# A change to a kernel

A Trainium2 kernel in raw Bass. Each change is traced through the code before it is run; then its result is given, and at the end why.

## The inputs

From the reference program:

~~~python
D_MODEL = 2048
BATCH = 1
SEQ = 512
DEPTH = 1
DEC_BATCH = 1
DEC_SEQ = 64
PAST_LEN = 128
CHUNK = 64
N_MIXERS = 4
D_MIX = D_MODEL
GROUP_W = D_MIX // N_MIXERS
SSM_HEAD_DIM = 64
SSM_HEADS = GROUP_W // SSM_HEAD_DIM
SSM_GROUPS = 2
SSM_STATE = 128
SSM_CONV = 4
SSM_CONV_DIM = GROUP_W + 2 * SSM_GROUPS * SSM_STATE
HGRN_HEAD_DIM = 128
HGRN_HEADS = GROUP_W // HGRN_HEAD_DIM
HGRN_F_FLOOR = 1e-30
FOX_HEAD_DIM = 64
FOX_HEADS = GROUP_W // FOX_HEAD_DIM
FOX_Q_BLOCK = 128
FOX_F_BIAS_INIT = 2.0
LRU_BLOCKS = 4
LRU_BLOCK_W = GROUP_W // LRU_BLOCKS
LRU_CONV = 4
LRU_C = 8.0
D_FF = -(-8 * D_MODEL // (3 * 256)) * 256
EPS = 1e-6
IN_WIDTHS = (GROUP_W, SSM_CONV_DIM, SSM_HEADS,
             GROUP_W, GROUP_W, GROUP_W, GROUP_W,
             GROUP_W, GROUP_W, GROUP_W, FOX_HEADS, GROUP_W,
             GROUP_W, GROUP_W)
D_IN = sum(IN_WIDTHS)
kernel_name = 'hybrid_ssd_hgrn2_fox_rglru_stream_step'
~~~

The reference program's inputs, by name, type and shape:

~~~text
x_prompt: float32 [1, 512, 2048]
x_sample: float32 [1, 64, 2048]
cache_fox_k: float32 [1, 1, 128, 8, 64]
cache_fox_v: float32 [1, 1, 128, 8, 64]
cache_fox_logf: float32 [1, 1, 128, 8]
state_ssm_conv: float32 [1, 1, 3, 1024]
state_ssm: float32 [1, 1, 8, 128, 64]
state_hgrn: float32 [1, 1, 4, 128, 128]
state_lru_conv: float32 [1, 1, 3, 512]
state_lru: float32 [1, 1, 512]
ln1: float32 [1, 2048]
ln2: float32 [1, 2048]
w_in: float32 [1, 2048, 6672]
w_out: float32 [1, 2048, 2048]
ssm_conv_w: float32 [1, 4, 1024]
ssm_conv_b: float32 [1, 1024]
ssm_dt_bias: float32 [1, 8]
ssm_a_log: float32 [1, 8]
ssm_d: float32 [1, 8]
ssm_norm: float32 [1, 512]
hgrn_lb_logits: float32 [1, 512]
hgrn_norm: float32 [1, 512]
fox_q_norm: float32 [1, 64]
fox_k_norm: float32 [1, 64]
fox_f_bias: float32 [1, 8]
lru_conv_w: float32 [1, 4, 512]
lru_conv_b: float32 [1, 512]
lru_w_r: float32 [1, 4, 128, 128]
lru_b_r: float32 [1, 512]
lru_w_i: float32 [1, 4, 128, 128]
lru_b_i: float32 [1, 512]
lru_lambda: float32 [1, 512]
w_gate: float32 [1, 2048, 5632]
w_up: float32 [1, 2048, 5632]
w_down: float32 [1, 5632, 2048]
~~~

## The kernel

This version passes the check below. Parts that the changes do not touch are left out, as marked.

~~~python
from contextlib import ExitStack
import concourse.bass as bass
from concourse import mybir
ACT = mybir.ActivationFunctionType
ALU = mybir.AluOpType
AX = mybir.AxisListType
F32 = mybir.dt.float32
F32R = mybir.dt.float32r
I8 = mybir.dt.int8
P = 128
D = 2048
KT = D // P
NP_TOK, NS_TOK = 512, 64
TOK = NP_TOK + NS_TOK
# ... lines 15 to 20 left out
CHUNKS = [(c * P, P) for c in range(4)] + [(NP_TOK, NS_TOK)]
# ... lines 22 to 33 left out
R_LN1, R_LN2, R_SCW, R_SCB, R_SCS, R_SNORM, R_HNORM, R_LB, R_LCW, R_LCB = (
# ... lines 35 to 86 left out
    for part, n, after in lru:
# ... lines 88 to 98 left out
N2 = KT
# ... lines 100 to 116 left out
PLAIN = ((0, 0, 0, True), (1, 1, 0, False), (2, 0, 3, True), (3, 1, 3, False),
# ... lines 118 to 138 left out
def window_of(u):
    t = u - UG
    inside = [m for m, f in enumerate(FIRST) if f <= t < f + UD]
# ... lines 142 to 151 left out
WOUT_SUMS = [(k, (0, 1)) for k in range(N2 - 2)] + [(k, (t,)) for t in range(2) for k in (N2 - 2, N2 - 1)]
# ... lines 153 to 164 left out
def hybrid_layer(nc, a, o):
# ... lines 166 to 168 left out
    with ctx:
        def fixed(name, shape, dt=F32):
            return ctx.enter_context(nc.sbuf_tensor(name, shape, dt))
        ident = fixed("ident", [P, P])
        ones = fixed("ones", [P, P])
        pcol = fixed("pcol", [P, 192])
        const = fixed("const", [P, 4])
        eps_col, zeros3 = const[:, 0:1], const[:, 1:4]
        def at(offset, name, shape, dt=F32):
            with ExitStack() as stack:
                if offset:
                    stack.enter_context(nc.sbuf_tensor(f"below_{name}", [P, offset // 4], F32))
                return stack.enter_context(nc.sbuf_tensor(name, shape, dt))
        h_hi = at(86016, "h_hi", [P, KT, TOK], F32R)
        h_lo = at(122880, "h_lo", [P, KT, TOK], F32R)
        raw = [at(159744 + i * 8192, f"raw{i}", [P, 16 * P]) for i in range(2)]
        w_hi = [at(176128 + i * 4096, f"w_hi{i}", [P, 8 * P], F32R) for i in range(RING)]
        w_lo = [at(192512 + i * 4096, f"w_lo{i}", [P, 8 * P], F32R) for i in range(RING)]
        with ExitStack() as r0:
# ... lines 188 to 199 stand in the diff
                return r1.enter_context(nc.sbuf_tensor(name, shape, dt))
            for par in range(2):
                for k in range(2, 6):
# ... lines 203 to 228 left out
            with nc.sbuf_tensor("scratch", [P, 7872], F32) as scratch:
                pass
            with nc.sbuf_tensor("fox_scratch", [P, 5824], F32), nc.sbuf_tensor("fx_ch", [P, 2, 704], F32R) as fx_chs:
                fx_ch = [fx_chs[:, i, :] for i in range(2)]
        y32 = at(0, "y32", [P, KT, TOK])
# ... lines 234 to 238 left out
        def x_tile(k):
            q = B11 if k < 8 else B21
            return xq[:, q:q + 2, k % 8, :]
# ... lines 242 to 321 left out
        pair = [ctx.enter_context(nc.psum_tensor(f"pair{i}", [P, 1024], F32)) for i in range(4)]
        def banks(t, n=HT):
            return t[:, :].rearrange("p (b n) -> p b n", b=2)[:, :, 0:n]
        def two(ap):
            return ap.rearrange("p (b n) -> p b n", b=2)
# ... lines 327 to 330 left out
        xT_dram = nc.dram_tensor("xT_spill", [KT, P, TOK], F32, kind="Internal").ap()
        glu_dram = nc.dram_tensor("glu_spill", [UG // 2, 2, P, 7, HT], F32, kind="Internal").ap()
        mixed_dram = nc.dram_tensor("mixed_spill", [KT, P, TOK], F32, kind="Internal").ap()
        S = {}
        for name in """
# ... lines 336 to 342 stand in the diff
        sd_conv sd_silu sd_tr sd_btok sd_vx sd_cb_psum sd_cbm sd_kv sd_state sd_bc_psum sd_bc_copied sd_argd sd_expd sd_attd
        sd_o sd_yv sd_sqd sd_stat sd_rstd sd_out
        hg_f hg_ln hg_cumd hg_ec hg_karg hg_kexp hg_kdd hg_tr hg_tok hg_diag hg_att0 hg_zarg hg_zexp hg_zd hg_lvl hg_lvld hg_kv
# ... lines 346 to 348 left out
        """.split():
            S[name] = ctx.enter_context(nc.semaphore(name))
        for name in """
        y_loaded xT_loaded0 xT_loaded first_done x2_done x2_squared x2_summed x2_spilled0 x2_spilled1
# ... lines 353 to 355 left out
        """.split():
            S[name] = ctx.enter_context(nc.semaphore(name))
        block = ctx.enter_context(nc.Block())
# ... lines 359 to 361 left out
            def tell(self, ins, name):
                self.count[name] = self.count.get(name, 0) + 1
                ins.then_inc(S[name], 1)
            def mark(self, ins, name):
                self.tell(ins, name)
                self.eng.wait_ge(S[name], self.count[name])
            def step(self, ins):
                self.mark(ins, self.step_name)
        @block.sync
        def _(sp):
            def load_vectors():
                def prow(r, n):
                    return prow0[r:r + n, :] if r < P else prow1[r - P:r - P + n, :]
                sp.wait_ge(S["prow_zeroed"], 1)
                for name, r, n in (("ln1", R_LN1, 16), ("ln2", R_LN2, 16), ("ssm_conv_b", R_SCB, 8),
                                   ("ssm_norm", R_SNORM, 4), ("hgrn_norm", R_HNORM, 4), ("hgrn_lb_logits", R_LB, 4),
                                   ("lru_conv_b", R_LCB, 4), ("lru_b_r", R_BR, 4), ("lru_b_i", R_BI, 4),
                                   ("lru_lambda", R_LAM, 4)):
                    sp.dma_start(prow(r, n), a[name][0].rearrange("(n p) -> n p", p=P)).then_inc(S["prow_loaded"], 16)
                sp.dma_start(prow(R_H0, 4), a["state_lru"][0, 0].rearrange("(n p) -> n p", p=P)
                             ).then_inc(S["prow_loaded"], 16)
                for name, r, j, n in (("ssm_conv_w", R_SCW, 4, 8), ("lru_conv_w", R_LCW, 4, 4)):
                    sp.dma_start(prow(r, j * n), a[name][0].rearrange("j (n p) -> (j n) p", p=P)
                                 ).then_inc(S["prow_loaded"], 16)
                for name, r, j, n in (("state_ssm_conv", R_SCS, 3, 8), ("state_lru_conv", R_LCS, 3, 4)):
                    sp.dma_start(prow(r, j * n), a[name][0, 0].rearrange("j (n p) -> (j n) p", p=P)
                                 ).then_inc(S["prow_loaded"], 16)
                for name, r in (("fox_q_norm", R_QN), ("fox_k_norm", R_KN)):
# ... lines 390 to 399 stand in the diff
                    sp.wait_ge(S["lo_done"], 2 * n - 2)
                dst = raw[n % 2][:, :].rearrange("p (k c) -> p k c", c=P)
                if kind == "small":
# ... lines 403 to 413 left out
                if n == 1:
                    sp.wait_ge(S["xt_copied"], 20)
                    for q in range(4):
                        sp.dma_start(xT_dram[4 * q:4 * q + 4].rearrange("k p t -> p k t"), xT0[:, 4 * q:4 * q + 4, :]
                                     ).then_inc(S["xt_spilled"], 16)
# ... lines 419 to 426 left out
            def load_unit(u):
                loaded = S[f"f_raw{u % 2}_loaded"]
                if u < UG:
                    dst = f_raw[u % 2][:, :].rearrange("p (k i c) -> p k i c", i=2, c=P)
                    for i, w in enumerate((w_gate, w_up)):
# ... lines 432 to 442 left out
            def spill_x(n):
# ... lines 444 to 446 left out
                sp.dma_start(to, x_tile(k)[:, half[0]:half[-1] + 1, :]).then_inc(
                    S["xt_spilled" if k < 8 else f"x2_spilled{int(half == (1,))}"], 16)
# ... lines 449 to 461 left out
            def load_x(n):
# ... lines 463 to 465 left out
                sp.dma_start(x_back[:, :, :].rearrange("p (k t) n -> p k (t n)", k=2),
                             xT_dram[2 * v:2 * v + 2].rearrange("k p t -> p k t")).then_inc(S["xT_loaded"], 16)
# ... lines 468 to 471 left out
            for q in range(4):
                if q == 1:
                    load_w_out(N1 + 2)
                for t in range(2):
                    sp.dma_start(xq[:, (B11 if q < 2 else B21) + t, 4 * (q % 2):4 * (q % 2) + 4, :],
                                 xT_dram[4 * q:4 * q + 4, :, t * HT:(t + 1) * HT].rearrange("k p n -> p k n")
                                 ).then_inc(S["xT_loaded" if q else "xT_loaded0"], 16)
            load_w_out(N1 + 3)
            sp.wait_ge(S["norm_lo"], KT)
            load_unit(0)
            for n in range(N1 + 4, N1 + N2):
                load_w_out(n)
                spill_x(n - N1 - 4)
            for n in range(N2 - 4, len(WOUT_SUMS)):
                spill_x(n)
            sp.wait_ge(S["half_used"], 2 * (N1 + N2))
# ... lines 488 to 509 left out
        def _(pool):
# ... lines 511 to 514 left out
            own.mark(pool.affine_select(out=ident[:, :], in_=ones[:, :], compare_op=ALU.is_equal, fill=0.0, base=0,
                                        pattern=[[-1, P]], channel_multiplier=1), "ident_made")
            def lo_half(u):
                value, at = u if isinstance(u, tuple) else (u, u)
                pool.wait_ge(S["hi_done"], value + 1)
                src, hi, lo = raw_half(at)
# ... lines 521 to 534 stand in the diff
                                        pattern=[[1, P]], channel_multiplier=-1))
            own.step(pool.affine_select(out=ident_r[:, :], in_=ones[:, :], compare_op=ALU.is_equal, fill=0.0, base=0,
                                        pattern=[[-1, P]], channel_multiplier=1))
            own.step(pool.memset(block_ones[:, :], 0.0))
# ... lines 539 to 542 left out
            lo_half(5)
            own.step(pool.memset(level_mask[:, :, :], 1))
            for lv in range(LEVELS):
                lo_half(6 + lv)
# ... lines 547 to 555 left out
            before = 2 * (N1 + N2)
            done = 6 + LEVELS
            whole = (before - done) // 4
            with pool.Fori(0, whole) as i:
                for j in range(4):
                    lo_half((i * 4 + (done + j), done + j))
            for u in range(done + whole * 4, before):
                lo_half(u)
        @block.tensor
        def _(pe):
            def mm(out, lhsT, rhs, start=True, stop=True, **kw):
                return nc.tensor.matmul(out, lhsT, rhs, start=start, stop=stop, **kw)
            def gemm_half(value, at, h, dst, inputs_of=None, middle=None, tokens=(0, 1)):
                pe.wait_ge(S["lo_done"], value + 1)
                wh, wl = w_hi[at % RING], w_lo[at % RING]
                for k in range(8):
                    if k == 4 and middle:
# ... lines 573 to 579 stand in the diff
                    for q, (w, x) in enumerate(((wh, h_hi), (wh, h_lo), (wl, h_hi))):
                        for b in tokens:
                            m = mm(dst[:, b * 512:b * 512 + HT], w[:, k * P:(k + 1) * P],
                                   x[:, kt, b * HT:(b + 1) * HT], start=first and q == 0, stop=last and q == 2)
                return m
            def sum_over_partitions(dst, src, mat, start=True, stop=True):
                for b in range(2):
                    m = mm(dst[:, b * 512:b * 512 + HT], mat[:, :], src[:, b * HT:(b + 1) * HT], start, stop)
                return m
            def chunk_transposes(dst, src):
                for c, (t_0, n) in enumerate(CHUNKS):
# ... lines 591 to 602 stand in the diff
                        pe.wait_ge(S["xt_copied"], i - 5)
# ... lines 604 to 618 stand in the diff
                    pe.transpose(pair[3][0:8, 0:P], past_logf[:, :], ident[:, :]).then_inc(S["sm_past_psum"], 1)
                else:
                    pe.wait_ge(S["sm_rows_ready"], 1)
                    chunk_transposes(pair[2], sm_rows[:, 0:TOK]).then_inc(S["sm_tr"], 1)
                    pe.wait_ge(S["sm_tot"], 1)
                    mm(pair[3][:, 512:552], ones[64:72, :], tot8[64:72, :, :].rearrange("p h c -> p (h c)")
                       ).then_inc(S["sm_tot_psum"], 1)
            def ssd(g, s, u):
# ... lines 627 to 635 left out
                elif s == 2:
# ... lines 637 to 640 left out
                    for c, (t_0, n) in enumerate(CHUNKS):
                        m = mm(pair[3][0:n, t_0:t_0 + n], part[u % 2, 0][:, t_0:t_0 + n], part[u % 2, 1][:, t_0:t_0 + n])
                    m.then_inc(S["sd_cb_psum"], 1)
                elif s == 3:
                    pe.wait_ge(S["sd_cbm"], g + 1)
                    for c, (t_0, n) in enumerate(CHUNKS):
                        dst = pair[3][:, c * 2 * P:(c + 1) * 2 * P] if c < 4 else pair[2][:, 0:2 * P]
                        m = mm(dst, sd_b[0:n, c, :], sd_vd[0:n, c, :])
                    m.then_inc(S["sd_kv"], 1)
                if 4 <= s <= 8:
                    hh = s - 5
                    if hh >= 0:
# ... lines 653 to 656 left out
                        for c, (t_0, n) in enumerate(CHUNKS):
                            out = pair[3][pb:pb + 64, t_0:t_0 + n]
                            m = mm(out, sd_v[0:n, c, vc], sd_att[0:n, t_0:t_0 + n], True, c == 0)
                            if c > 0:
                                m = mm(out, sd_s[:, c - 1 if c < 4 else 4, vc], sd_cd[:, t_0:t_0 + n], False, True)
                        m.then_inc(S["sd_o"], 1)
                    if hh < 3:
# ... lines 664 to 668 left out
                        row = ident[64:72, 64 + h:65 + h].to_broadcast([8, P])
                        mm(pair[2][:, 0:512], row, small_cum[64:72, 0:512])
                        mm(pair[2][:, 512:TOK], row, small_cum[64:72, 512:TOK]).then_inc(S["sd_bc_psum"], 1)
# ... lines 672 to 713 left out
            def level(n, lv, u):
# ... lines 715 to 718 left out
                bank = pair[3][:, 512 * (lv % 2):512 * (lv % 2) + 512]
# ... lines 720 to 725 left out
            def fox_scores(n, i):
# ... lines 727 to 731 left out
                bank = pair[2][:, 512 * (i % 2):512 * (i % 2) + 512]
# ... lines 733 to 836 left out
            pe.transpose(pair[2][0:O_ALL, 0:P], out_col[:, :], ident[:, :]).then_inc(S["oc_psum"], 1)
# ... lines 838 to 847 left out
            def sum_of_squares(t):
                pe.wait_ge(S["x2_summed"], N2 + 2 * t)
                mm(pair[3][:, 512 * t:512 * t + HT], ones[:, :], ss2[:, t * HT:(t + 1) * HT]).then_inc(S["ss_psum"], 1)
# ... lines 851 to 863 left out
            def plain_product(i):
                w, x, bank, begins = PLAIN[i]
# ... lines 866 to 877 left out
            def product(s):
# ... lines 879 to 902 left out
                if u == 1 and p == 2:
                    pe.wait_ge(S["rstd_ready"], 3)
                pe.wait_ge(S["lo_by_dve"], split(s))
                wh, wl, dst = f_hi[slot_of(s)], f_lo[slot_of(s)], psum_of(u, BANK_OF[p])
                for j in range(n):
# ... lines 908 to 916 left out
                    for q, (w, x) in enumerate(((wh, x_hi), (wh, x_lo), (wl, x_hi))):
                        m = mm(dst, w[:, j * P:(j + 1) * P], x, p < 4 and j == 0 and q == 0,
                               j == n - 1 and q == 2, skip_group_check=p > 3)
                m.then_inc(S["f_used"], 1)
            def out_step(q, c):
                i = 5 * q + c
                t_0, n = CHUNKS[c]
# ... lines 924 to 929 left out
                bank = pair[2 + i % 4 // 2][0:n, 512 * (i % 2):512 * (i % 2) + 512]
                for f in range(4):
                    m = pe.transpose(bank[:, f * P:(f + 1) * P], y_tile(BLOCKS_AT[q] + f)[:, t_0:t_0 + n], ident[:, :])
# ... lines 933 to 942 left out
        def _(act):
            own = Own(act, "act_step")
            def fn(out, in_, f, **kw):
                return nc.scalar.activation(out, in_, f, **kw)
            def hi_half(value, at):
                n = at // 2
                if at % 2 == 0:
                    extra = 16 if n % 2 == 0 else 0
                    act.wait_ge(S[f"raw{n % 2}_loaded"], (value - at) * 4 + (16 * (n // 2 + 1) + extra))
                if at >= RING:
                    act.wait_ge(S["half_used"], value - 3)
                src, hi, _ = raw_half(at)
                fn(hi, src, ACT.Copy).then_inc(S["hi_done"], 1)
            def squares(out, src, name):
                own.tell(fn(out, src, ACT.Square), name)
            def rstd_of(out, psum, width, name, src_name, count):
                act.wait_ge(S[src_name], count)
                own.step(fn(out, psum, ACT.Ln, scale=1.0 / width, bias=eps_col))
                own.mark(fn(out, out, ACT.Exp, scale=-0.5), name)
# ... lines 962 to 980 stand in the diff
                                  (cols[64:72, C_BIAS:C_BIAS + 1], a["ssm_dt_bias"]),
                                  (cols[64:72, C_A:C_A + 1], a["ssm_a_log"])):
                    act.dma_start(dst2, src.rearrange("a h -> h a")).then_inc(S["bias_loaded"], 16)
                act.dma_start(ssm_d8[:, :], a["ssm_d"].to_broadcast([P, 8])).then_inc(S["bias_loaded"], 16)
# ... lines 985 to 988 left out
            def evacuate(n):
                kind, unit, pt, u = BLOCKS[n]
                if kind == "small":
                    return
                act.wait_ge(S["half_used"], 2 * n + 2)
                if u >= 2:
# ... lines 995 to 1002 stand in the diff
                        "cq": 0, "ck": 1, "cv": 2, "cg": 3, "dx": 0, "dg": 1}[pt]
                dst = part[u % 2, slot]
                if pt in ("B", "C", "x0", "x1", "dx"):
                    if pt == "dx":
                        state = pcol[:, R_LCS:R_LCS + 12].rearrange("p (j t) -> p j t", j=3)[:, :, unit]
                    else:
                        tile = {"x0": 2 * unit, "x1": 2 * unit + 1, "B": 4 + unit, "C": 6 + unit}[pt]
                        state = pcol[:, R_SCS:R_SCS + 24].rearrange("p (j t) -> p j t", j=3)[:, :, tile]
                    fn(dst[:, 0:3], zeros3, ACT.Copy)
                    fn(dst[:, PAD - 1:PAD], zeros3[:, 0:1], ACT.Copy)
                    fn(dst[:, SAMPLE_AT:SAMPLE_AT + 3], state, ACT.Copy)
                    fn(dst[:, 3:3 + HT], src[:, 0:HT], ACT.Copy)
                    fn(dst[:, 3 + HT:SAMPLE_AT], src[:, 512:512 + NP_TOK - HT], ACT.Copy)
                    ins = fn(dst[:, SAMPLE_AT + 3:SAMPLE_AT + 3 + NS_TOK], src[:, 512 + NP_TOK - HT:512 + HT], ACT.Copy)
                elif pt == "f":
                    fn(two(part[u % 2, 4][:, 0:TOK]), banks(src), ACT.Sigmoid, scale=-1.0)
                    ins = fn(two(dst[:, 0:TOK]), banks(src), ACT.Sigmoid)
                else:
                    f = {"z0": ACT.Silu, "z1": ACT.Silu, "q": ACT.Silu, "g": ACT.Silu, "cg": ACT.Sigmoid,
                         "dg": ACT.Gelu_apprx_tanh}.get(pt, ACT.Copy)
                    ins = fn(two(dst[:, 0:TOK]), banks(src), f)
# ... lines 1024 to 1031 left out
            def small(n, s, u):
                if s == 0:
                    act.wait_ge(S["sm_abs"], 1)
                    own.mark(fn(sm_e[:, 0:CONV], sm_e[:, 0:CONV], ACT.Exp, scale=-1.0), "sm_exp")
# ... lines 1036 to 1038 left out
                else:
                    act.wait_ge(S["sm_arg_ready"], 1)
                    fn(sm_rows[32:64, 0:TOK], small_cum[64:96, :], ACT.Copy)
                    own.mark(fn(sm_rows[96:P, 0:TOK], sm_arg[64:96, 0:TOK], ACT.Exp), "sm_rows_ready")
                    act.wait_ge(S["sm_tr"], 1)
                    fn(small_col[:, 0:4, :], pair[2][:, 0:512].rearrange("p (c n) -> p c n", c=4), ACT.Copy)
                    own.mark(fn(small_col[0:64, 4, :], pair[2][0:64, 512:640], ACT.Copy), "sm_col")
# ... lines 1046 to 1048 left out
                    fn(cum_t[0:32, :], sm_cf[0:32, :], ACT.Copy)
                    own.mark(fn(cum_s[64:96, :], sm_cf[0:32, :], ACT.Copy), "sm_fox2")
# ... lines 1051 to 1053 left out
            def ssd(g, s, u):
# ... lines 1055 to 1059 left out
                elif s == 1:
                    for i, j in enumerate((0, 2, 1, 3)):
# ... lines 1062 to 1136 left out
            def fox_act(n, i):
# ... lines 1138 to 1140 left out
                bank = pair[2][:, 512 * (i % 2):512 * (i % 2) + 512]
                own.tell(fn(fx_ex[i % 2][0:m_, 0:keys], bank[0:m_, 0:keys], ACT.Exp,
                            bias=cols[0:m_, C_NM + i % 2:C_NM + i % 2 + 1],
# ... lines 1144 to 1194 left out
            def lru(n, s, u):
# ... lines 1196 to 1201 left out
                elif s == 1:
# ... lines 1203 to 1206 left out
                    for dst, src, r in lb:
                        ins = fn(dst.rearrange("p (b n) -> p b n", b=2), banks(src, 290), ACT.Sigmoid,
                                 bias=pcol[:, r + n:r + n + 1])
# ... lines 1210 to 1275 left out
            def x_hi(k, halves=(0, 1)):
                src = input_of(k)
                for b in halves:
                    act.wait_ge(S["x_made"], 8 * k + 4 * b + 4 if k < 4 else (37, 33, 35, 39)[k - 4] + b)
                    if k == 0:
                        act.wait_ge(S["lo_done"], 2 * (N1 + N2))
                    elif k == 1:
                        act.wait_ge(S["half_used"], 2 * (N1 + N2))
# ... lines 1284 to 1337 left out
            for j in range(N2):
# ... lines 1339 to 1342 left out
                if j == N2 - 2:
                    act.wait_ge(S["norm_lo"], KT)
                    for w in range(4):
                        plain_hi(w)
                if 0 < j < N2 - 1:
                    wout_squares(j - 1)
            for n in (N2 - 2, N2 - 1):
                wout_squares(n)
            rstd_of(rstd2[:, 0:HT], pair[3][:, 0:HT], D, "rstd_ready", "ss_psum", 2)
            x_hi(0)
            wout_squares(N2)
            x_hi(1, (0,))
            wout_squares(N2 + 1)
            x_hi(1, (1,))
            rstd_of(rstd2[:, HT:TOK], pair[3][:, 512:512 + HT], D, "rstd_ready", "ss_psum", 3)
# ... lines 1358 to 1392 left out
        def _(dve):
            own = Own(dve, "dve_step")
            V = nc.vector
            def tt(out, x, y, op):
                return V.tensor_tensor(out, x, y, op)
            def ts(out, x, s1, s2=None, op0=ALU.mult, op1=None):
                if s2 is None:
                    return V.tensor_scalar(out, x, s1, None, op0)
                return V.tensor_scalar(out, x, s1, s2, op0, op1)
# ... lines 1402 to 1428 stand in the diff
            own.step(V.memset(cols[64:P, C_SGN:C_SGN + 1], 1.0))
            own.step(ts(cols[:, C_QN:C_QN + 1], pcol[:, R_QN:R_QN + 1], 64 ** -0.5))
            V.memset(sm_cf[0:32, :], 0.0)
            V.memset(sm_cf[64:P, :], 1.0)
            own.step(V.memset(sm_cf[32:64, :], 1.0))
            own.step(ts(cum_t[64:P, :], sm_cf[64:P, :], -1.0))
            own.step(V.tensor_copy(cum_s[0:64, :], sm_cf[64:P, :]))
            own.step(tt(sel_fox[:, :], ident[:, 0:8], ident[:, 32:40], ALU.add))
            for r in (64, 96):
                own.step(tt(sel_fox[:, :], sel_fox[:, :], ident[:, r:r + 8], ALU.add))
            lg = pcol[:, R_LB:R_LB + 4]
            own.mark(tt(cols[:, C_LB:C_LB + 4], lg, lg, ALU.subtract), "cols_set")
            def conv(dst, x, w_base, stride, b_col):
                own.step(ts(dst, x[:, 3:3 + CONV], pcol[:, w_base + 3 * stride:w_base + 3 * stride + 1], b_col,
                            ALU.mult, ALU.add))
                for j in (2, 1, 0):
                    ins = stt(dst, x[:, j:j + CONV], pcol[:, w_base + j * stride:w_base + j * stride + 1], dst,
# ... lines 1446 to 1453 left out
            def small(n, s, u):
                if s == 0:
                    dve.wait_ge(S["half_used"], 2)
                    dve.wait_ge(S["bias_loaded"], 64)
                    own.tell(ts(two(sm_z[:, 0:TOK]), banks(pair[0]), cols[:, C_BIAS:C_BIAS + 1],
                                cols[:, C_SGN:C_SGN + 1], ALU.add, ALU.mult), "evac_done")
                    own.step(ts(sm_z[:, TOK:CONV], pcol[:, R_LAM:R_LAM + 4], -1.0))
# ... lines 1461 to 1463 left out
                    own.mark(stt(sm_e, sm_z, -1.0, sm_z, ALU.mult, ALU.max), "sm_abs")
# ... lines 1465 to 1467 left out
                    own.step(ts(sm_t, sm_e, 2.0, None, ALU.add))
                    own.step(V.reciprocal(sm_t, sm_t))
                    own.step(tt(sm_s, sm_e, sm_t, ALU.mult))
                    own.step(tt(sm_s2, sm_s, sm_s, ALU.mult))
                    own.step(ts(sm_t, sm_s2, 1.0 / 17))
                    for c in (15, 13, 11, 9, 7, 5, 3):
                        own.step(stt(sm_t, sm_t, 1.0 / c, sm_s2, ALU.add, ALU.mult))
                    own.step(stt(sm_t, sm_t, 1.0, sm_s, ALU.add, ALU.mult))
                    own.step(ts(sm_z, sm_z, 0.0, None, ALU.max))
                    own.step(stt(sm_z, sm_t, 2.0, sm_z, ALU.mult, ALU.add))
                    own.step(ts(cols[:, C_LS8:C_LS8 + 4], sm_z[:, TOK:CONV], -8.0))
                    own.step(ts(cols[:, C_NLS8:C_NLS8 + 4], sm_z[:, TOK:CONV], 8.0))
                    own.step(ts(sm_rows[0:32, 0:TOK], sm_z[0:32, 0:TOK], -1.0))
                    own.step(V.tensor_copy(sm_rows[64:96, 0:TOK], sm_z[64:96, 0:TOK]))
                    dve.wait_ge(S["sm_a"], 1)
                    own.step(V.reciprocal(cols[:, C_T:C_T + 4], cols[:, C_LB:C_LB + 4]))
                    own.step(tt(cols[:, C_T:C_T + 4], cols[:, C_T:C_T + 4], cols[:, C_LB:C_LB + 4], ALU.mult))
                    own.step(tt(cols[:, C_LB:C_LB + 4], cols[:, C_T:C_T + 4], cols[:, C_T:C_T + 4], ALU.subtract))
                    own.step(ts(cols[:, C_1MLB:C_1MLB + 4], cols[:, C_LB:C_LB + 4], -1.0, 1.0, ALU.mult, ALU.add))
                    own.step(ts(sm_arg[64:96, 0:TOK], sm_z[64:96, 0:TOK], cols[64:96, C_A:C_A + 1], -1.0,
# ... lines 1488 to 1609 left out
            def z_take(n, lv):
                h = 1 << lv
                dve.wait_ge(S["hg_lvl"], LEVELS * n + lv + 1)
                bank = pair[3][:, 512 * (lv % 2):512 * (lv % 2) + 512]
# ... lines 1614 to 1690 left out
            def fox_dve(n, i):
# ... lines 1692 to 1694 left out
                bank = pair[2][:, 512 * (i % 2):512 * (i % 2) + 512]
# ... lines 1696 to 1736 left out
            def lru(n, s, u):
                lr_x, lr_r, lr_i, lr_th, lr_a, lr_m = lr_tiles[n % 2]
                if s == 0:
# ... lines 1740 to 1745 left out
                    own.mark(conv(lr_x, x, R_LCW + n, 4, pcol[:, R_LCB + n:R_LCB + n + 1]), "lr_conv")
                elif s == 1:
                    dve.wait_ge(S["lr_act"], n + 1)
                    own.step(tt(lr_m, lr_a, lr_a, ALU.mult))
                    own.mark(stt(lr_m, lr_m, 1.0, lr_th, ALU.add, ALU.mult), "lr_m2")
                elif s == 2:
# ... lines 1752 to 1756 left out
                    own.step(V.tensor_tensor_scan(lr_r[:, SAMPLE_AT:SAMPLE_AT + NS_TOK],
                                                  lr_a[:, SAMPLE_AT:SAMPLE_AT + NS_TOK],
                                                  lr_m[:, SAMPLE_AT:SAMPLE_AT + NS_TOK],
                                                  pcol[:, R_H0 + n:R_H0 + n + 1], ALU.mult, ALU.add))
# ... lines 1761 to 1778 left out
            def split_y(ks):
                for k in ks:
                    dve.wait_ge(S["norm_hi"], KT + k + 1)
                    own.tell(tt(h_lo[:, k, :], y32[:, k, :], h_hi[:, k, :].bitcast(F32), ALU.subtract), "norm_lo")
            split_y(range(12))
            for kind, n, s, u in TAIL:
                mixers[kind](n, s, u)
# ... lines 1786 to 1791 stand in the diff
                    dve.wait_ge(S["first_done"], k - N2 + 3)
                else:
                    dve.wait_ge(S["half_used"], 2 * k + 2 * N1 + 2)
                x = x_tile(k)[:, half[0]:half[-1] + 1, :]
                own.tell(tt(x, x, banks(pair[(k + 3) % 4])[:, half[0]:half[-1] + 1, :], ALU.add), "x2_done")
            def add_squares(n):
# ... lines 1798 to 1801 left out
                ss = two(ss2[:, :])[:, half[0]:half[-1] + 1, :]
                own.tell(tt(ss, ss, two(sq2[n % 2][:, :])[:, half[0]:half[-1] + 1, :], ALU.add), "x2_summed")
            def combine(u, which):
# ... lines 1805 to 1809 left out
                elif which == 1:
# ... lines 1811 to 1813 left out
                    own.tell(tt(source(u, 1), source(u, 2), quadrant(u, 0, 0), ALU.subtract), "s_made")
                elif which == 2:
                    own.tell(tt(source(u, 3), quadrant(u, 0, 0), quadrant(u, 1, 0), ALU.subtract), "s_made")
                else:
                    dve.wait_ge(S["s_made"], 4 * u - 2)
                    dve.wait_ge(S["lo_by_dve"], split(step_of(u, 1)))
                    own.tell(tt(source(u, 4), quadrant(u, 0, 1), source(u, 1), ALU.subtract), "s_made")
            def plain_lo(w):
                dve.wait_ge(S["f_hi_done"], w + 1)
                own.tell(tt(tiles(f_lo[w], 0), quadrant(0, w // 2, w % 2), tiles(f_hi[w], 0).bitcast(F32), ALU.subtract),
                         "lo_by_dve")
            def lo_of(s):
                u, p = at_step(s)
                if s < PRODUCTS:
                    dve.wait_ge(S["f_hi_done"], split(s))
                    slot = slot_of(s)
                    own.tell(tt(tiles(f_lo[slot], u), source(u, p), tiles(f_hi[slot], u).bitcast(F32), ALU.subtract),
                             "lo_by_dve")
            def x_scaled(q, k0):
                t = q in (B12, B22)
                for j in range(8):
                    own.tell(stt(xq[:, q, j, :], xq[:, q, j, :], pcol[:, R_LN2 + k0 + j:R_LN2 + k0 + j + 1],
                                 rstd2[:, t * HT:(t + 1) * HT], ALU.mult, ALU.mult), "x_made")
            def x_combined(k, x, y):
                for b in range(2):
                    c = slice(4 * b, 4 * b + 4)
                    own.tell(tt(input_of(k)[:, c, :], x[:, c, :], y[:, c, :], ALU.subtract), "x_made")
            def x_lo(k, halves=(0, 1)):
                src = input_of(k)
                for b in halves:
                    c = slice(4 * b, 4 * b + 4)
                    dve.wait_ge(S["in_hi"], 2 * k + b + 1)
                    if (k, b) == (0, 1):
                        dve.wait_ge(S["half_used"], 2 * (N1 + N2) - 1)
                    own.tell(tt(part_at(LO_AT[k])[:, c, :], src[:, c, :], part_at(HI_AT[k])[:, c, :].bitcast(F32),
                                ALU.subtract), "in_lo")
# ... lines 1850 to 1884 left out
            def visit(u, p):
# ... lines 1886 to 1896 left out
                if t in X_ADDED and p == 2:
                    dve.wait_ge(S["xT_loaded"], 96 + 16 * (X_ADDED.index(t) + 1))
                    own.tell(tt(s6[:, 0:4, :], s6[:, 0:4, :], x_back[:, :, :], ALU.add), "x_made")
                if p in (0, 3, 5, 6):
# ... lines 1901 to 1914 left out
                    else:
                        own.tell(tt(s6[:, 1:3, :], s6[:, 1:3, :], psum_two(u, Z), ALU.add), "u_evac")
                        if u >= LAST_C:
                            dve.wait_ge(S["u_evac"], read_of(u, 4)[1])
                            own.tell(tt(s6[:, 1:3, :], s6[:, 1:3, :], s6[:, 4:5, :].to_broadcast([P, 2, HT]), ALU.add),
# ... lines 1920 to 1925 left out
            def step(s):
                if s > 8:
                    u, p = at_step(s - 1)
                    if u < UG:
                        evacuate_unit(u, p)
                    else:
                        visit(u, p)
                u, i = divmod(s - 1, 7)
                if i in (3, 4, 5):
                    if u + 1 < U_ALL:
                        combine(u + 1, i - 3)
                elif i == 1:
                    combine(u, 3)
                lo_of(s + 2)
                if u % 2 == 0 and u <= UG:
                    if i == 0:
                        combine_glu(u // 2 - 1)
                    elif i == 2:
                        glu_lo_of(u // 2 - 1)
            def out_copy(q, c):
                i = 5 * q + c
                n = CHUNKS[c][1]
                if i % 2 == 0 and q == 3:
                    dve.wait_ge(S["out_psum"], i + 1)
# ... lines 1950 to 1960 stand in the diff
            add_squares(N2 - 1)
            dve.wait_ge(S["rstd_ready"], 2)
            dve.wait_ge(S["xt_spilled"], 64 + 16 * 8)
            x_scaled(B11, 0)
            add_residual(N2)
# ... lines 1966 to 1968 left out
            add_residual(N2 + 1)
            add_squares(N2)
            x_lo(1, (0,))
            add_squares(N2 + 1)
            x_lo(1, (1,))
            dve.wait_ge(S["rstd_ready"], 3)
# ... lines 1975 to 2028 left out
~~~

## The check

Each version is built for the chip and then run in the instruction-level simulator with its race detector on. The run must end, and the outputs must be finite and agree with the reference within bounds. A version can fail by a data race, a semaphore race, a deadlock, NaN or inf, wrong values, a read of memory that it has not written, or a refusal by the build. The simulator fills memory that was never written with NaN and refuses most reads of bytes that still belong to an earlier tile. The race detector takes semaphore waits and drains, with what follows from them, as order. Queue order serves between TensorE's matmuls and transposes, except in the row-tile case below; on another engine it does not order a compute instruction's write after an earlier compute instruction's read, whatever the distance. It also counts as data races, when nothing orders them, two engines on one PSUM bank and 32-partition quadrant, reads included; two matmuls from different row tiles of one tiling mode into one bank and quadrant; and two Pool instructions in which different Q7 cores both read or both write the same 16 partitions, the cores being counted from each operand's start partition. A wait on an engine's compute instruction covers its earlier compute instructions. Most reads of SBUF or PSUM bytes last written under another tensor's name are refused, padding included.

## Change 1, to the kernel above

~~~diff
--- before.py
+++ after.py
@@ -188,12 +188,13 @@
             xT0 = r0.enter_context(nc.sbuf_tensor("xT0", [P, KT, TOK], F32))
             xtok = r0.enter_context(nc.sbuf_tensor("xtok", [P, 5, D], F32))
             ss_tok = r0.enter_context(nc.sbuf_tensor("ss_tok", [P, 8], F32))
+            rms_tok = r0.enter_context(nc.sbuf_tensor("rms_tok", [P, 8], F32))
+            rstd_tok = r0.enter_context(nc.sbuf_tensor("rstd_tok", [P, 8], F32))
             prow0 = r0.enter_context(nc.sbuf_tensor("prow0", [P, P], F32))
             prow1 = r0.enter_context(nc.sbuf_tensor("prow1", [64, P], F32))
         sq0 = at(208896, "sq0", [P, D])
-        over_xtok = xtok[:, :, :].rearrange("p c d -> p (c d)")
-        t0 = [over_xtok[:, k * TOK:(k + 1) * TOK] for k in range(KT)]
-        rstd0 = over_xtok[:, KT * TOK:(KT + 1) * TOK]
+        diag = at(217088, "diag", [P, 5, P])
+        rms0 = at(219648, "rms0", [P, TOK])
         part = {}
         with ExitStack() as r1:
             def arena(name, shape, dt=F32):
@@ -336,7 +337,7 @@
         dve_step act_step pool_step
         ident_made consts_made raw0_loaded raw1_loaded hi_done lo_done half_used evac_done
         rows_loaded0 rows_loaded1 rows_loaded2 rows_loaded3 rows_loaded4 rows_loaded5 prow_loaded prow_zeroed pcol_psum pcol_ready
-        xt_psum xt_copied xt_spilled x_squared ss_psum rstd_ready norm_t norm_hi norm_lo h_lo_even h_lo_odd
+        xt_psum xt_copied xt_spilled x_squared rms_made diag_made ss_psum rstd_ready norm_hi norm_lo h_lo_made
         cols_set bias_loaded cache_loaded lru_w_loaded ssm_in_loaded hgrn_in_loaded
         sm_abs sm_exp sm_a sm_arg_ready sm_rows_ready sm_past_psum sm_tr sm_col sm_tot sm_tot_psum sm_etot sm_fox sm_fox2 logf_out
         y_done y_stored
@@ -390,10 +391,9 @@
                     for k in range(2):
                         sp.dma_start(prow(r, 1)[:, 64 * k:64 * k + 64], a[name]).then_inc(S["prow_loaded"], 16)
             for c, (t_0, n) in enumerate(CHUNKS):
-                if c == 3:
-                    load_vectors()
                 src = a["x_prompt"][0, t_0:t_0 + n, :] if c < 4 else a["x_sample"][0]
                 sp.dma_start(xtok[0:n, c, :], src).then_inc(S[f"rows_loaded{c}"], 16)
+            load_vectors()
             w_in = a["w_in"][0].rearrange("(k p) c -> p k c", p=P)
             for n, (kind, unit, pt, u) in enumerate(BLOCKS):
                 if n >= 2:
@@ -521,14 +521,9 @@
                 pool.tensor_tensor(lo, src, hi.bitcast(F32), ALU.subtract).then_inc(S["lo_done"], 1)
             lo_half(0)
             lo_half(1)
-            for k in range(1, KT, 2):
-                pool.wait_ge(S["norm_hi"], k + 1)
-                pool.tensor_tensor(h_lo[:, k, :], t0[k], h_hi[:, k, :].bitcast(F32), ALU.subtract).then_inc(S["h_lo_odd"], 1)
-                if k == 9:
-                    lo_half(2)
+            lo_half(2)
             lo_half(3)
-            pool.wait_ge(S["h_lo_even"], KT // 2)
-            pool.wait_ge(S["h_lo_odd"], KT // 2)
+            pool.wait_ge(S["h_lo_made"], KT)
             pool.wait_ge(S["xt_spilled"], 64)
             lo_half(4)
             own.step(pool.affine_select(out=tri[:, :], in_=ones[:, :], compare_op=ALU.is_ge, fill=0.0, base=0,
@@ -573,7 +568,7 @@
                         fox_item(*middle)
                     kt = 8 * h + k
                     if inputs_of == 0:
-                        pe.wait_ge(S["h_lo_odd" if kt % 2 else "h_lo_even"], kt // 2 + 1)
+                        pe.wait_ge(S["h_lo_made"], kt + 1)
                     elif inputs_of is not None:
                         pe.wait_ge(S["norm_lo"], inputs_of - KT + kt + 1)
                     first, last = (h == 0 and k == 0), (h == 1 and k == 7)
@@ -591,12 +586,9 @@
                     m = pe.transpose(dst[0:n, c * P:(c + 1) * P], src[:, t_0:t_0 + n], ident[:, :])
                 return m
             pe.wait_ge(S["ident_made"], 1)
-            def token_sums(c):
-                t_0, n = CHUNKS[c]
-                pe.wait_ge(S["x_squared"], c + 1)
-                return mm(pair[3][:, t_0:t_0 + n], ss_tok[0:n, c:c + 1].to_broadcast([n, P]), ident[0:n, 0:n])
             for c, (t_0, n) in enumerate(CHUNKS):
                 pe.wait_ge(S[f"rows_loaded{c}"], 16)
+                pe.wait_ge(S["diag_made"], c + 1)
                 for q in range(4):
                     i = 4 * c + q
                     if i >= 6:
@@ -604,15 +596,15 @@
                     bank = pair[(i % 6) // 2][:, 512 * (i % 2):512 * (i % 2) + 512]
                     for r in range(4):
                         k = 4 * q + r
-                        m = pe.transpose(bank[:, r * n:(r + 1) * n], xtok[0:n, c, k * P:(k + 1) * P], ident[0:n, 0:n])
+                        m = mm(bank[:, r * n:(r + 1) * n], xtok[0:n, c, k * P:(k + 1) * P], diag[0:n, c, 0:n])
                     m.then_inc(S["xt_psum"], 1)
-                if c > 0:
-                    token_sums(c - 1)
-            token_sums(4).then_inc(S["ss_psum"], 1)
-            pe.wait_ge(S["xt_copied"], 18)
-            pe.wait_ge(S["prow_loaded"], 16 * 19)
-            pe.transpose(pair[2][:, 0:P], prow0[:, :], ident[:, :])
-            pe.transpose(pair[2][:, P:P + 64], prow1[:, :], ident[0:64, 0:64]).then_inc(S["pcol_psum"], 1)
+                if c == 3:
+                    pe.wait_ge(S["prow_loaded"], 16 * 19)
+                    pe.transpose(pair[3][:, 640:640 + P], prow0[:, :], ident[:, :])
+                    pe.transpose(pair[3][:, 640 + P:640 + P + 64], prow1[:, :], ident[0:64, 0:64]).then_inc(S["pcol_psum"], 1)
+            for c, (t_0, n) in enumerate(CHUNKS):
+                m = mm(pair[3][:, t_0:t_0 + n], rms_tok[0:n, c:c + 1].to_broadcast([n, P]), ident[0:n, 0:n])
+            m.then_inc(S["ss_psum"], 1)
             def small(n, s, u):
                 if s == 0:
                     pe.wait_ge(S["cache_loaded"], 48)
@@ -962,19 +954,21 @@
             for c, (t_0, n) in enumerate(CHUNKS):
                 act.wait_ge(S[f"rows_loaded{c}"], 16)
                 own.mark(fn(sq0[0:n, :], xtok[0:n, c, :], ACT.Square, accum_out=ss_tok[0:n, c:c + 1]), "x_squared")
-            rstd_of(rstd0, pair[3][:, 0:TOK], D, "rstd_ready", "ss_psum", 1)
+                own.tell(fn(rms_tok[0:n, c:c + 1], ss_tok[0:n, c:c + 1], ACT.Sqrt, scale=1.0 / D, bias=eps_col[0:n, :]),
+                         "rms_made")
+            hi_half(0, 0)
             act.wait_ge(S["pcol_psum"], 1)
-            own.mark(fn(pcol[:, :], pair[2][:, 0:192], ACT.Copy), "pcol_ready")
-            hi_half(0, 0)
+            own.mark(fn(pcol[:, :], pair[3][:, 640:832], ACT.Copy), "pcol_ready")
             hi_half(1, 1)
             for k in range(KT):
                 if k == 6:
                     hi_half(2, 2)
-                act.wait_ge(S["norm_t"], k + 1)
-                own.tell(fn(h_hi[:, k, :], t0[k], ACT.Copy), "norm_hi")
+                act.wait_ge(S["xt_copied"], 16 + k // 4 + 1)
+                own.tell(fn(h_hi[:, k, :], xT0[:, k, :], ACT.Copy, scale=pcol[:, R_LN1 + k:R_LN1 + k + 1]), "norm_hi")
+            act.wait_ge(S["ss_psum"], 1)
+            own.mark(fn(rms0[:, :], pair[3][:, 0:TOK], ACT.Copy), "rstd_ready")
             def load_small():
-                act.wait_ge(S["h_lo_even"], KT // 2)
-                act.wait_ge(S["h_lo_odd"], KT // 2)
+                act.wait_ge(S["h_lo_made"], KT)
                 act.wait_ge(S["xt_spilled"], 64)
                 act.wait_ge(S["cols_set"], 1)
                 for dst2, src in ((cols[0:8, C_BIAS:C_BIAS + 1], a["fox_f_bias"]),
@@ -995,8 +989,7 @@
                     act.wait_ge(S["y_done"], Y_AFTER[u - 2])
                 if n == 1:
                     act.wait_ge(S["evac_done"], 1)
-                    act.wait_ge(S["h_lo_even"], KT // 2)
-                    act.wait_ge(S["h_lo_odd"], KT // 2)
+                    act.wait_ge(S["h_lo_made"], KT)
                     act.wait_ge(S["xt_spilled"], 64)
                 src = pair[n % 2]
                 slot = {"B": 0, "C": 1, "x0": 2, "x1": 3, "z0": 4, "z1": 5, "q": 0, "f": 1, "i": 2, "g": 3,
@@ -1402,27 +1395,29 @@
             def stt(out, x, s, y, op0, op1):
                 return V.scalar_tensor_tensor(out=out, in0=x, scalar=s, in1=y, op0=op0, op1=op1)
             own.mark(V.memset(prow1[:, :], 0.0), "prow_zeroed")
+            def diagonal(c):
+                n = CHUNKS[c][1]
+                dve.wait_ge(S["rms_made"], c + 1)
+                own.step(V.reciprocal(rstd_tok[0:n, c:c + 1], rms_tok[0:n, c:c + 1]))
+                own.tell(ts(diag[0:n, c, 0:n], ident[0:n, 0:n], rstd_tok[0:n, c:c + 1]), "diag_made")
+            dve.wait_ge(S["ident_made"], 1)
+            diagonal(0)
             for c, (t_0, n) in enumerate(CHUNKS):
                 for q in range(4):
                     i = 4 * c + q
+                    if q == 2 and c < 4:
+                        diagonal(c + 1)
                     dve.wait_ge(S["xt_psum"], i + 1)
                     bank = pair[(i % 6) // 2][:, 512 * (i % 2):512 * (i % 2) + 4 * n]
                     own.tell(V.tensor_copy(xT0[:, 4 * q:4 * q + 4, t_0:t_0 + n], bank.rearrange("p (r n) -> p r n", r=4)),
                              "xt_copied")
             dve.wait_ge(S["xt_copied"], 20)
             dve.wait_ge(S["pcol_ready"], 1)
-            dve.wait_ge(S["rstd_ready"], 1)
-            def h_lo_tile(k):
+            for k in range(KT):
                 dve.wait_ge(S["norm_hi"], k + 1)
-                own.tell(tt(h_lo[:, k, :], t0[k], h_hi[:, k, :].bitcast(F32), ALU.subtract), "h_lo_even")
-            for k in range(KT):
-                own.tell(stt(t0[k], xT0[:, k, :], pcol[:, R_LN1 + k:R_LN1 + k + 1], rstd0, ALU.mult, ALU.mult), "norm_t")
-                if k % 2 == 0 and k >= 2:
-                    dve.wait_ge(S["norm_t"], k - 1)
-                    h_lo_tile(k - 2)
-            h_lo_tile(KT - 2)
-            dve.wait_ge(S["h_lo_even"], KT // 2)
-            dve.wait_ge(S["h_lo_odd"], KT // 2)
+                own.tell(stt(h_lo[:, k, :], xT0[:, k, :], pcol[:, R_LN1 + k:R_LN1 + k + 1], h_hi[:, k, :].bitcast(F32),
+                             ALU.mult, ALU.subtract), "h_lo_made")
+            dve.wait_ge(S["h_lo_made"], KT)
             dve.wait_ge(S["xt_spilled"], 64)
             own.step(V.memset(cols[:, :], 0.0))
             own.step(V.memset(cols[0:64, C_SGN:C_SGN + 1], -1.0))
@@ -1786,6 +1781,12 @@
             split_y(range(12, KT))
             dve.wait_ge(S["xT_loaded0"], 32)
             own.step(V.memset(ss2[:, :], 0.0))
+            def unscale(k):
+                if k == 0:
+                    dve.wait_ge(S["rstd_ready"], 1)
+                elif k == 4:
+                    dve.wait_ge(S["xT_loaded"], 96)
+                own.step(tt(x_tile(k), x_tile(k), two(rms0[:, :]), ALU.mult))
             def add_residual(n):
                 k, half = WOUT_SUMS[n]
                 if half == (0,):
@@ -1950,11 +1951,13 @@
                     if i >= 4:
                         dve.wait_ge(S[f"out_stored{i % 4}"], 16 * (i // 4))
                     V.tensor_copy(y_tok[i % 4][0:n, :], pair[2 + i % 4 // 2][0:n, 0:512]).then_inc(S["out_copied2"], 1)
+            unscale(0)
+            unscale(1)
             for n in range(N2 - 1):
-                if n == 4:
-                    dve.wait_ge(S["xT_loaded"], 96)
                 add_residual(n)
                 add_squares(n)
+                if n + 2 < N2:
+                    unscale(n + 2)
             for w in range(4):
                 plain_lo(w)
             add_residual(N2 - 1)
~~~

### Trace

1. Hunks in order.
 - Allocation: `rms_tok`, `rstd_tok` [P,8] join r0. `over_xtok`, `t0`, `rstd0` go. `diag` at 217088 [P,5,P] and `rms0` at 219648 [P,TOK] arrive.
 - Semaphores: `rms_made`, `diag_made`, `h_lo_made` replace `norm_t`, `h_lo_even`, `h_lo_odd`.
 - SP: `load_vectors()` moves after all five row loads.
 - Pool: the odd `h_lo` work goes; waits become `h_lo_made`.
 - PE: `gemm_half` wait; transposes become matmuls with `diag`; pcol transposes move to pair[3] columns 640:832 at c==3; row sums use `rms_tok`.
 - ACT: Sqrt per chunk; `hi_half(0,0)` before pcol; `h_hi` from `xT0` times ln1; `rms0` copied from PSUM; later waits renamed.
 - DVE: `diagonal`; `h_lo` by one stt; `unscale(k)` multiplies x back by rms before residuals.

2. Space. `diag` occupies 5*128*4 = 2560 bytes, 217088 to 219648. `rms0` takes 2304 bytes, 219648 to 221952. `sq0` is 208896 + 8192 = 217088, so it abuts `diag`. The name `at` gives an offset counted from the top of the fixed tensors, which lie below it in the stack: ident 512, ones 512, pcol 768, const 16 give 1808 bytes. The at-offsets are therefore relative to about 1808, and `rms0` ends at about 223760, counted from the first fixed tensor. With 224 KiB = 229376 less 16 KiB scratch the skill page's usable figure would be about 212992, yet the passing `sq0` ends at about 1808 + 217088 = 218896, above that. This kernel therefore does not reserve the full scratch. Against 229376 there remain about 5600 bytes, less whatever is reserved. Whether anything smaller is reserved cannot be read from the printed lines. `w_lo` ends at 192512 + 4*4096 = 208896 if RING is 4, as `value - 3` and the 16384-byte gap from `w_hi` suggest.

3. r0 space. xT0 16*576*4 = 36864; xtok 40960; ss_tok 32; two more 32s; prow0 512; prow1 512: 78944 bytes, below 86016. No overlap with `h_hi`.

4. Who else lies at 217088 to 221952? The left-out lines 234 to 238 and 242 to 321 define xq, x_back and FFN buffers, and they are not printed. `rms0` must live until `unscale(15)`, near the end of w_out. The passing code has nothing printed above 217088. `x_tile` blocks sit in xq, whose offset is unseen. The FFN uses (`f_raw`, loaded by `load_unit(0)` after `norm_lo`) may reach high; unseen, so not decided here.

5. `diag` reads. `diagonal(c)` writes `diag[0:n, c, 0:n]`, and PE reads exactly `diag[0:n, c, 0:n]` after `diag_made >= c+1`. For c=4, n=64 both sides match. `rms_tok[0:n,c]` is written by Sqrt after `own.mark` on `x_squared`, so ss_tok is complete. `rstd_tok` is stepped before ts reads it. `ident` is covered by `dve.wait_ge(S["ident_made"], 1)`. `eps_col[0:n,:]` needs `const` to be ready: the former use came after `ss_psum`, while the new first use follows only rows_loaded0 and Square. Who writes eps_col? The lines around 511 to 514 (Pool) and 943 to 953 (ACT) are left out, with `consts_made` in the list of semaphores. `ident_made` is a mark after ones. Does ACT wait? The hunk at 962 starts at the chunk loop, and the ACT body just before it (958 to 961) shows `rstd_of` only, then the hunk's first line. Lines 939 to 951 define helpers and 962 opens the loop, so no ACT wait on `consts_made` precedes in print; lines 960 to 961 are the ones left out between `rstd_of` and the loop.

6. The arithmetic of that gap: `rstd_of` ends at source line 961. The hunk header starts at 962 with `for c`. The lines between are printed, so the ACT stream begins with the loop. Counting back: `def _(act)` follows "933 to 942 left out", so it is line 943; own 944; fn 945, 946; hi_half 947 to 955; squares 956, 957; rstd_of 958 to 961. The loop is 962. So ACT has no wait before it.

7. ACT's order against the eps writer. In the old code `rstd_of` waited `ss_psum`, which PE raised after `ident_made`, and eps was then ordered through Pool's mark. In the new code ACT waits `rows_loaded0` (a DMA from SP) and its own `x_squared`. Who writes `const`? The printed DVE start is line 1392 left out, then `own = Own(dve...)`; between `stt` and the loop only `prow1` memset is printed, so DVE does not write it there. Pool's start, lines 511 to 514, precedes `ident_made` and is left out; it must hold the `ones` memset, and is the only place left for eps_col and zeros3, since ACT's early stream is fully printed and PE and SP cannot memset. SP is `load_vectors` plus loads: `sp.wait_ge(S["prow_zeroed"], 1)` waits on DVE, not Pool, and now comes after the row loads anyway.

8. Could ACT be ordered after Pool otherwise? Question: does a row load wait on Pool? `sp.dma_start(xtok[0:n, c, :], src)` carries no wait. `x_squared` is ACT's own. So Sqrt of chunk 0 reads `eps_col` with no edge from the Pool memset. Its first `own.mark` waits only on ACT. The later `rms_made` goes to DVE, which waits on `ident_made` itself, but that orders DVE, not ACT. Likewise `sq0` Square uses no const. A write before Block entry is another place to look: lines between 356 and 358, such as memsets before `block`, are printed as the block line directly after the semaphores, and left-out 359 to 361 are the Own class head. Memsets on `nc` before the block at 242 to 321 would be outside any engine body; that is possible but the name `consts_made` argues for an in-block writer.

9. Remaining places. PE banks: matmuls of chunk c, i from 4c, use pairs 0 to 2, with `xt_copied >= i-5` for reuse. pcol at pair[3][:,640:832] lies in bank 1 of pair[3], while row sums at columns 0:576 write bank 0 and columns 512:576 of bank 1. ACT reads 640:832 after `pcol_psum`; PE then writes `pair[3][:, 512:576]` (c==4) in the same bank, quadrants 0 to 3, with no wait on `pcol_ready`. The four chunk-4 products (i=16 to 19) come between, but they order nothing on ACT's side: ACT reaches the pcol copy after `hi_half(0,0)`, which waits on raw0. The PE gates are `rows_loaded4`, `diag_made >= 5` and `xt_copied >= 14`, none implying `pcol_ready`. DVE raises the last two before its `pcol_ready` wait.

10. So the PE write of `pair[3][:, 512:576]` and the ACT read of `pair[3][:, 640:832]` touch one bank and all quadrants, unordered. The Trainium skill's PSUM page says bank × quadrant is the unit, whatever the columns. Does `rms_tok` reading add order? It needs no PE wait on `rms_made`, but `diag_made` 5 follows DVE's `rms_made` 5, an ACT tell before the pcol copy. That orders ACT's Sqrt before PE, not the copy. The race is certain to be unordered.

11. Other links. `xT_dram` spills `xT0` at `xt_copied` 20, now x*rstd, and `unscale` restores it with rms. `h_hi` uses ACT scale pointer pcol, and `h_lo` recomputes the same product; rounding is consistent. `unscale(k)` for k≥4 waits 96 on `xT_loaded`, and k=2,3 lie in q=0, loaded under `xT_loaded0`. `rms0` is marked on `rstd_ready` 1, so later counts 2 and 3 are unchanged. Spill readiness and `h_lo_made` waits carry no cycle: PE's pcol wait needs `prow_loaded`, fed by SP after `prow_zeroed`, raised first by DVE.

12. Ranking. The bank conflict of step 10 rests wholly on printed lines and no wait orders it. The eps_col read of step 8 is also unordered if Pool writes it, and would come earlier, as a race or a never-written read; its writer is unseen. Both point to an unordered access, and the forecast is a data race, with the eps fault the alternative that could show as an unwritten read.

Verdict before the run: it fails with a data race (chance of passing: 6 in 100).

### Result

The version failed with a data race.

~~~text
RaceCondition: Single-core race (core 0)
READ(const) without proper synchronization with prior op WRITE(const) which is Pool instruction #6, but this READ is only synchronized with Pool instructions through #4.
Prior Instruction I-698 :  PL Memset wait:S[pool_step]>=1 out=[dt.float32@const_set:[[4, 128], [1, 4]]] mode=Const constant=0  update:S[pool_step]++1
Current Instruction I-21334 : ACT Activation wait:S[x_squared]>=1 out=[dt.float32@rms_tok_set:[[8, 128], [1, 1]]] in=[dt.float32@ss_tok_set:[[8, 128], [1, 1]], dt.float32@const_set:[[4, 128], [1, 1]], 0.00048828125, 0] func=ActivationFunctionType.Sqrt  update:S[rms_made]++1
~~~

## Trying a fix

Steps 5 to 8 found it: `Sqrt` reads `const` behind only `x_squared`, unordered with Pool #6. `ident_made` follows that memset; `consts_made` may be too late. Step 10's bank race needs `pcol_ready`. Copying `rms0` first also makes `norm_hi` and `h_lo_made` imply `ss_psum`, protecting `rms_tok` and `pair[3]`.

~~~diff
--- before.py
+++ after.py
@@ -603,4 +603,5 @@
                     pe.transpose(pair[3][:, 640:640 + P], prow0[:, :], ident[:, :])
                     pe.transpose(pair[3][:, 640 + P:640 + P + 64], prow1[:, :], ident[0:64, 0:64]).then_inc(S["pcol_psum"], 1)
+            pe.wait_ge(S["pcol_ready"], 1)
             for c, (t_0, n) in enumerate(CHUNKS):
                 m = mm(pair[3][:, t_0:t_0 + n], rms_tok[0:n, c:c + 1].to_broadcast([n, P]), ident[0:n, 0:n])
@@ -952,4 +953,5 @@
                 own.step(fn(out, psum, ACT.Ln, scale=1.0 / width, bias=eps_col))
                 own.mark(fn(out, out, ACT.Exp, scale=-0.5), name)
+            act.wait_ge(S["ident_made"], 1)
             for c, (t_0, n) in enumerate(CHUNKS):
                 act.wait_ge(S[f"rows_loaded{c}"], 16)
@@ -961,4 +963,6 @@
             own.mark(fn(pcol[:, :], pair[3][:, 640:832], ACT.Copy), "pcol_ready")
             hi_half(1, 1)
+            act.wait_ge(S["ss_psum"], 1)
+            own.mark(fn(rms0[:, :], pair[3][:, 0:TOK], ACT.Copy), "rstd_ready")
             for k in range(KT):
                 if k == 6:
@@ -966,6 +970,4 @@
                 act.wait_ge(S["xt_copied"], 16 + k // 4 + 1)
                 own.tell(fn(h_hi[:, k, :], xT0[:, k, :], ACT.Copy, scale=pcol[:, R_LN1 + k:R_LN1 + k + 1]), "norm_hi")
-            act.wait_ge(S["ss_psum"], 1)
-            own.mark(fn(rms0[:, :], pair[3][:, 0:TOK], ACT.Copy), "rstd_ready")
             def load_small():
                 act.wait_ge(S["h_lo_made"], KT)
~~~

The Pool memset precedes `ident_made`, so `Sqrt` becomes ordered. PE writes columns 512:576 of `pair[3]` only after ACT has read 640:832. No cycle arises: `pcol_ready` needs the prow transposes, which precede the row sums, and `ss_psum` needs nothing from `norm_hi`. What remains is a clash of `diag` or `rms0` with buffers in left-out lines, or a later unordered reuse. That risk is moderate. Chance of passing: 77 in 100.

The patched version passed the check.

The run confirms that the patched version is free of the reported fault; it was not run on a chip. The waits on `ident_made` and `pcol_ready` supply the missing order, but no run tested a hunk alone. Moving the `rms0` copy orders more than the message asked: every `h_hi` copy now also waits for the row sums. That tensors in left-out lines overlie `rms_tok` was a guess, as was that `consts_made` comes too late.

## Why change 1 failed

A wait on an engine's compute instruction covers its earlier compute instructions, by the check's rule, so `ident_made` also covers Pool's const memset if that memset comes before it. The memset's line is among those left out; the passing run bears the order out, since the wait on `ident_made` is the only one the patch adds ahead of Sqrt. In the passing kernel the first `eps_col` read was in `rstd_of`, after `ss_psum`, which PE raised only after its own wait on `ident_made`. The change moved the read ahead of that chain.

The architecture page of the Trainium skill says that engines run in parallel, synchronize only through semaphores, and that unsynced access is a real hazard. So a chip is exposed too: Sqrt may take stale bias bytes. How often is not run.

The trace in hindsight. The final ranking put another fault first: step 12 rested the forecast on the `pair[3]` bank conflict, while the message reports the `eps_col` read, which step 8 had found exactly and step 12 kept as the earlier alternative.

False: step 5, "lines 960 to 961 are the ones left out"; they are printed as the last two body lines of `rstd_of`, as step 6 recounts. Step 5 is also wrong that ACT lines 943 to 953 are left out and that lines 939 to 951 define helpers: 933 to 942 are left out, and 943 to 961 are printed as the head of the ACT body and its helpers.

Step 7 inferred the writer from left-out Pool lines; the message confirms Pool, which settles step 8's doubt about a write outside the block.

The second fault, columns 512:576 against ACT's read of 640:832 in one bank, is unordered by the printed lines, though no message names it. The patched version lacks it: PE waits on `pcol_ready` first.

To carry over. When a change makes an engine use a shared constant earlier than before, check that the new use is still ordered, directly or through other engines, after the write of the constant, since the old order may have come through a semaphore the new code reaches later.
